# A change to a kernel

A Trainium2 kernel in Tile. Each change is traced through the code before it is run; then its result is given, and at the end why.

## The inputs

From the reference program:

~~~python
D_MODEL = 1024
BATCH = 1
SEQ = 256
DEPTH = 1
HEAD_DIM = 64
SB_HEADS = (D_MODEL // 2) // HEAD_DIM
DIFF_HEADS = (D_MODEL // 2) // (2 * HEAD_DIM)
SB_WIDTH = SB_HEADS * HEAD_DIM
DIFF_WIDTH = DIFF_HEADS * 2 * HEAD_DIM
MIX_WIDTH = SB_WIDTH + DIFF_WIDTH
IN_WIDTH = 3 * MIX_WIDTH
D_FF = -(-8 * D_MODEL // (3 * 256)) * 256
Q_BLOCK = 128
ROPE_THETA = 10000.0
NORM_EPS = 1e-6
SUBLN_EPS = 1e-5
DEPTH_2 = 2
N_Q_HEADS = 8
N_KV_HEADS = 2
Q_PER_KV = N_Q_HEADS // N_KV_HEADS
WINDOW = 128
ATTN_BLOCK = 128
ATTN_Q_WIDTH = N_Q_HEADS * HEAD_DIM
ATTN_KV_WIDTH = N_KV_HEADS * HEAD_DIM
N_RET_HEADS = 8
RET_KEY_DIM = 32
RET_VAL_DIM = 64
RET_CHUNK = 128
RET_QK_WIDTH = N_RET_HEADS * RET_KEY_DIM
RET_V_WIDTH = N_RET_HEADS * RET_VAL_DIM
D_FF_DENSE = 2816
N_EXPERTS = 8
TOP_K = 2
D_FF_EXPERT = 1408
N_DENSE_LAYERS = (DEPTH_2 + 1) // 2
N_MOE_LAYERS = DEPTH_2 // 2
IN_WIDTH_2 = sum(IN_SIZES)
DEEPNORM_ALPHA = (2 * DEPTH_2) ** 0.25
DEEPNORM_BETA = (8 * DEPTH_2) ** -0.25
def setup_inputs(seed=0):
    out = dict(first_inputs(seed))
    for name, value in second_inputs(seed + 1).items():
        if name != "x":
            out[name + "_2"] = value
    return out
def setup_inputs(seed=0):
    import zlib
    import numpy as np
    out = dict(_drawn_inputs(seed))
    spreads = {}
    factors = {'diff_q_norm_g': 4.317,
     'diff_k_norm_g': 5.42,
     'lambda_q1': 55.884,
     'lambda_k2': 2.822,
     'diff_subln_g': 4.792,
     'ffn_norm_g': 4.291,
     'ln_emb_g_2': 2.692,
     'ln_emb_b_2': 2.697,
     'b_gate_2': 52.355,
     'sink_logits_2': 61.75,
     'decay_fwd_2': 21.896,
     'decay_bwd_2': 22.016,
     'w_o_attn_2': 2.729,
     'router_b_2': 52.558}
    for name, (base, spread) in spreads.items():
        noise = np.random.default_rng([zlib.crc32(name.encode()), seed]).standard_normal(out[name].shape)
        drawn = base * np.exp(spread * noise) if base else spread * noise
        out[name] = jnp.asarray(drawn.astype(out[name].dtype))
    for name, factor in factors.items():
        out[name] = (out[name] * factor).astype(out[name].dtype)
    return out
~~~

## The kernel

This version passes the check below. Parts that the changes do not touch are left out, as marked.

~~~python
import math
from collections import deque
from itertools import cycle
from contextlib import ExitStack
import numpy as np
import concourse.bass as bass
import concourse.tile as tile
from concourse import mybir
from concourse._compat import with_exitstack
import concourse._compat as _compat
def _warn_once_fixed(msg, *args, **kwargs):
    kwargs.pop("level", None)
# ... lines 13 to 24 left out
P = 128
# ... lines 26 to 30 left out
NE = 8
NEG = -1.0e30
ALPHA = 4.0 ** 0.25
# ... lines 34 to 37 left out
PLACES = NE + 1 + MORE
KEEP = 3 * P
EXP_LN = "natural_log_exp_and_others"
YROW = [0] + [i * (P + 1) + 64 for i in range(1, NE)]
YROWS = YROW[-1] + P + 1
_C = {}
def _const_pack():
# ... lines 45 to 63 left out
    half = 32
    inv = (np.float32(10000.0) ** (-np.arange(half, dtype=np.float32) / np.float32(half))).astype(np.float32)
# ... lines 66 to 73 left out
    for n, a in cols.items():
# ... lines 75 to 77 left out
        arrs.append(a)
# ... lines 79 to 95 left out
class Weights:
    def __init__(self, b, plan):
        self.b, self.plan = b, plan
        self.pieces, self.where = [], []
        for i, (name, r0, kt, c0, n, perm, phase) in enumerate(plan or []):
            for k in range(0, kt, rows_of(n)):
                self.pieces.append((i, k, min(rows_of(n), kt - k), n, perm))
                self.where.append(phase)
# ... lines 104 to 108 left out
        self.raw, self.conv = {}, {}
# ... lines 110 to 113 left out
        self.arenas = [b.rawt]
        self.rp = 0, 0
        self.room = [max(1024, p[3]) for p in self.pieces]
        self.pos = {}
        self.at = 0
        self.dry = plan is None
        self.list = []
        self.ap = None
    def want(self, name, r0, kt, c0, n, perm=False):
        if self.dry:
            self.list.append((name, r0, kt, c0, n, perm, (self.b.nphase, self.b.extra, self.b.tail)))
            return [(min(rows_of(n), kt - k), Null(), Null()) for k in range(0, kt, rows_of(n))]
        out = []
        for k in range(0, kt, rows_of(n)):
# ... lines 128 to 131 left out
            h, l = self.conv.pop(self.used)
            out.append((kn, h, l))
# ... lines 134 to 137 left out
    def room_for(self):
        name, _, kt, _, n, _, _ = self.plan[self.nraw]
        m = kt * n if name[0][:3] == "moe" else 2048
        r, at = self.rp
        for _ in range(len(self.arenas) + 1):
            if at + m <= self.arenas[r].shape[-1]:
                break
            r, at = (r + 1) % len(self.arenas), 0
# ... lines 146 to 151 stand in the diff
        slot = self.room_for()
        self.rp = slot[0], slot[2]
        raw = self.arenas[slot[0]][:, slot[1]:slot[1] + kt * n].rearrange("p (k c) -> p k c", k=kt)
        w = self.ap(name)
        w = w[r0:r0 + kt * P, c0:c0 + n].rearrange("(k p) c -> p k c", p=P)
        step = 2 if i == 0 and len(self.plan) > 1 else kt
        for k in range(0, kt, step):
            self.b.nc.sync.dma_start(raw[:, k:k + step], w[:, k:k + step])
        self.raw[i] = raw, slot
        self.nraw += 1
    def convert(self):
# ... lines 163 to 166 left out
        src = self.raw[i][0][:, k:k + kn]
        if self.where[self.nconv] is None:
# ... lines 169 to 176 left out
        else:
            assert self.where[self.nconv] == self.b.nphase
            hi, lo = (self.b.tmp.tile([P, 2, 512], F32R, name="wx", tag="wx", bufs=2 * self.b.extra)
# ... lines 180 to 187 left out
        if perm:
            for j in range(kn):
                s = src[:, j].rearrange("p (g i d) -> p i g d", g=2, i=4)
                h, o = (v[:, j, :n].rearrange("p (i g d) -> p i g d", g=2, i=4) for v in (hi, lo))
                nc.scalar.activation(h, s, AF.Copy)
                nc.vector.tensor_sub(o, s, h)
        else:
            nc.scalar.activation(hi[:, :kn, :n], src, AF.Copy)
# ... lines 196 to 199 left out
        if not self.left[i]:
            self.raw.pop(i)
    def pump(self, first=False):
# ... lines 203 to 207 left out
        for _ in range(1 if self.nconv > self.used + 1 else 2):
# ... lines 209 to 212 left out
        while self.nraw < len(self.plan) and self.room_for():
            if self.b.place is None and isinstance(self.plan[self.nraw][0][1:][-1], str):
# ... lines 215 to 218 left out
        for _ in range(0 if self.dry else n):
            self.convert()
    def free(self):
        w = self.where[self.nconv]
        if w is not None and abs(w) != self.b.nphase:
# ... lines 224 to 226 left out
        if w is None:
# ... lines 228 to 232 left out
        at = self.at if self.at + m <= PIECES * 1024 else 0
        return at, at + m
    def clear(self, done):
        at, end = self.spot()
        return all(self.pos[i][1] <= at or self.pos[i][0] >= end
                   for i in range(done, self.nconv) if self.where[i] is None)
class Build:
    def __init__(self, tc, ctx, a, out, stop=None, start=None, plan=None):
        self.tc, self.nc, self.a, self.out = tc, tc.nc, a, out
        self.stop, self.start = stop, start
        pool = lambda name, bufs, **kw: ctx.enter_context(tc.tile_pool(name=name, bufs=bufs, **kw))
        self.const = pool("const", 1)
        self.rawt = pool("raw", 1).tile([P, RAW_BUFS * 2048], F32, name="raw")
# ... lines 246 to 254 left out
        self.W = Weights(self, plan)
        self.W.ap = self.weight
# ... lines 257 to 262 left out
    def weight(self, name):
        ap = self.a[name[0]]
        for i in name[1:]:
            if isinstance(i, str):
                if i not in self.regs:
                    t, j = self.place if i[0] == "p" else self.order, int(i[1:])
                    self.regs[i] = self.nc.sync.value_load(t[0:1, j:j + 1], min_val=0, max_val=NE - 1)
# ... lines 270 to 273 left out
    def phase(self, name, b4, b2, b1, extra=0, ahead=99, tail=0):
# ... lines 275 to 277 left out
        if self.tmp is not None:
            self.tmpcm.__exit__(None, None, None)
        self.tmpcm = self.tc.tile_pool(name=name, bufs=1, reuse_waits="tile")
        self.tmp = self.tmpcm.__enter__()
        self.nb = {"b4": b4, "b2": b2, "b1": b1}
    def spawn(self, g, delay=0):
        def late():
            for _ in range(delay):
                yield
            yield from g
        t = late()
        self.threads.append(t)
        return t
    def step(self):
        for t in list(self.threads):
            if next(t, "end") == "end":
# ... lines 294 to 314 left out
    def _b(self, shape, name, dt, tag, cap):
# ... lines 316 to 319 left out
        t = self.tmp.tile([P, cap], dt, name=name, tag=tag, bufs=self.nb[tag])
# ... lines 321 to 323 left out
    def b2(self, shape, name, dt=F32):
        return self._b(shape, name, dt, "b2", 512)
    def b1(self, shape, name, dt=F32):
        return self._b(shape, name, dt, "b1", 256)
    def vtile(self, name):
        return self.act.tile([P, D], F32, name=name, tag="vec", bufs=3)
# ... lines 330 to 335 left out
    def c(self, n, a=0, b=None):
# ... lines 337 to 339 left out
        return t[:, s + a:e if b is None else s + b]
    def xT_tiles(self, name="xT"):
        h = self.act.tile([P, KD, S], F32R, name=name + "h", tag="xTh", bufs=2)
        l = self.act.tile([P, KD, S], F32R, name=name + "l", tag="xTl", bufs=2)
        return h, l
    def nat_tiles(self, name):
        return [self.act.tile([P, D], F32, name=f"{name}{t}", tag="xnat", bufs=2) for t in range(2)]
# ... lines 347 to 357 left out
    def natural(self, name, c0, n, x, r0=0, kt=KD, k0=0, ps=None, start=True, stop=True, between=None,
                pieces=False, work=None):
        if ps is None:
# ... lines 361 to 421 left out
    def split(self, hi, lo, src, scale=None):
        nc = self.nc
        if scale is None:
            nc.scalar.activation(hi, src, AF.Copy)
            nc.vector.tensor_sub(lo, src, hi)
        else:
            nc.scalar.activation(hi, src, AF.Copy, scale=scale)
            nc.vector.scalar_tensor_tensor(lo, src, scale, hi, op0=OP.mult, op1=OP.subtract)
    def to_T(self, x, src, t, k0=0, nk=KD, scale=None, s0=0, late=None):
        ts = slice(t * P, (t + 1) * P)
        for g in range(0, nk, 4):
# ... lines 433 to 437 left out
            if late is None:
                self.split(hi, lo, ps, scale)
            else:
                self.nc.scalar.activation(hi, ps, AF.Copy)
                late.append(lambda a=(lo, ps, hi): self.nc.vector.tensor_sub(*a))
    def rstd(self, out, ms, eps, n=1):
        nc = self.nc
        nc.gpsimd.tensor_scalar(out, ms, eps, None, op0=OP.add)
        nc.gpsimd.tensor_tensor(out, out, self.mhalf[:, :n], op=OP.pow)
    def vec(self, src, name="vec", eng=None):
        t = self.vtile(name)
        (eng or self.nc.gpsimd).dma_start(t, src[None, :].to_broadcast([P, D]))
        return t
    def bcast(self, src, n, name):
        t = self.small.tile([P, n], F32, name=name, bufs=2)
        self.nc.gpsimd.dma_start(t, src[None, :].to_broadcast([P, n]))
        return t
    def rms_half(self, st, x, hf, dve=False):
        if hf == 0:
            st["ms"] = self.small.tile([P, 2], F32, name="ms")
            st["h"] = self.vtile("h")
        sl = slice(hf * 512, (hf + 1) * 512)
        if dve:
            self.nc.vector.scalar_tensor_tensor(st["h"][:, sl], x[:, sl], 1.0 / 1024.0, x[:, sl], op0=OP.mult,
                                                op1=OP.mult, accum_out=st["ms"][:, hf:hf + 1])
        else:
            self.nc.scalar.activation(st["h"][:, sl], x[:, sl], AF.Square, scale=1.0 / 32.0,
                                      accum_out=st["ms"][:, hf:hf + 1])
    def rms_apply(self, st, x, g):
        nc = self.nc
        ms, h = st["ms"], st["h"]
        rs = self.small.tile([P, 1], F32, name="rs")
        nc.gpsimd.tensor_scalar(rs, ms[:, 0:1], ms[:, 1:2], 1e-6, op0=OP.add, op1=OP.add)
        nc.gpsimd.tensor_tensor(rs, rs, self.mhalf[:, :1], op=OP.pow)
        for i in range(2):
            sl = slice(i * 512, (i + 1) * 512)
            nc.vector.scalar_tensor_tensor(h[:, sl], x[:, sl], rs, g[i] if isinstance(g, list) else g[:, sl],
                                           op0=OP.mult, op1=OP.mult)
        return h
    def ln_half(self, st, x, hf):
        if hf == 0:
            st["st"] = self.small.tile([P, 2, 6], F32, name="lnst")
        self.nc.vector.bn_stats(st["st"][:, hf], x[:, hf * 512:(hf + 1) * 512])
    def ln_stats(self, st):
        mv = self.small.tile([P, 2], F32, name="lnmv")
        self.nc.vector.bn_aggr(mv, st["st"])
        rs = self.small.tile([P, 1], F32, name="rs")
        self.rstd(rs, mv[:, 1:2], 1e-5)
        return mv, rs
    def ln_apply(self, st, x, g, b, o=None, store=None):
        nc = self.nc
        mv, rs = st["mv"] if "mv" in st else self.ln_stats(st)
        o = x if o is None else o
        for i in range(2):
            sl = slice(i * 512, (i + 1) * 512)
            nc.vector.scalar_tensor_tensor(o[:, sl], x[:, sl], mv[:, 0:1], g[:, sl], op0=OP.subtract, op1=OP.mult)
            nc.vector.scalar_tensor_tensor(o[:, sl], o[:, sl], rs, b[:, sl], op0=OP.mult, op1=OP.add)
            if store:
                store(sl, o[:, sl])
    def residual(self, x, scale, ln):
        vecs, st = [], [{}, {}]
        def finish(t, hf=None, ps=None):
            if t is None:
                if ln:
                    vecs.extend(self.vec(v) for v in ln)
                return
            if hf is None:
                if ln:
                    self.ln_apply(st[t], x[t], *vecs)
                return
            sl = slice(hf * 512, (hf + 1) * 512)
            if scale == 1.0:
                self.nc.vector.tensor_add(x[t][:, sl], x[t][:, sl], ps)
            else:
                self.nc.vector.scalar_tensor_tensor(x[t][:, sl], x[t][:, sl], scale, ps, op0=OP.mult, op1=OP.add)
            if ln:
                self.ln_half(st[t], x[t], hf)
        return finish
    def transition(self, gen, acc, finish, T):
        W = self.W
        for t, hf in gen:
            late = []
# ... lines 520 to 531 left out
        W.budget = 0 if T else None
    def setup(self):
# ... lines 534 to 537 left out
        for hf in range(2):
            sl = slice(hf * 512, (hf + 1) * 512)
# ... lines 540 to 586 left out
        for hf in range(2):
# ... lines 588 to 596 left out
    def swiglu_dense(self, xT, T, w1, w3, w2, finish, nextT):
# ... lines 598 to 605 left out
        acc = hT = None
        chunks = [(0, 512), (512, 512), (1024, 256)] + [(c, 512) for c in range(1280, DFF, 512)]
        for i, (c0, n) in enumerate(chunks):
# ... lines 609 to 621 left out
            if i:
# ... lines 623 to 625 left out
                if acc is None:
                    acc = self.accs()
# ... lines 628 to 667 left out
    def block1(self):
# ... lines 669 to 680 left out
        for t in range(2):
            st = {}
# ... lines 683 to 697 left out
        self.W.budget = 0
# ... lines 699 to 727 left out
        acc = self.accs()
        for _ in self.down(wo, acc, 0, 512, [v[:, 0:4] for v in mixT], True, False):
# ... lines 730 to 732 left out
        st, h2 = [{}, {}], {}
        xT2 = self.xT_tiles()
        def finish(t, hf=None, ps=None):
            if hf is None:
                h2[t] = self.rms_apply(st[t], x[t], g2)
                return
            sl = slice(hf * 512, (hf + 1) * 512)
            nc.vector.tensor_add(x[t][:, sl], x[t][:, sl], ps)
            self.rms_half(st[t], x[t], hf)
# ... lines 742 to 753 left out
        def T(t, late=None):
# ... lines 755 to 763 left out
        nc.scalar.activation(sq, ps, AF.Square, scale=0.125)
# ... lines 765 to 800 left out
        nc.scalar.activation(ab, ab, AF.Exp, scale=-1.0)
# ... lines 802 to 828 left out
        for _ in range(3 * t):
# ... lines 830 to 881 left out
        nc.scalar.activation(sq, o, AF.Square, scale=128.0 ** -0.5)
# ... lines 883 to 892 left out
    def log_sigmoid(self, x, shape, name):
# ... lines 894 to 896 left out
        nc.scalar.activation(e, e, AF.Exp, scale=-1.0)
# ... lines 898 to 901 left out
    def decays(self, l):
        lgs = []
        for nm in ("decay_bwd_2", "decay_fwd_2"):
# ... lines 905 to 907 left out
            lgs.append(lg)
            yield
        self.lgs = lgs
    def mixer(self, l, xT, T, finish, nextT):
# ... lines 912 to 917 left out
        tD = self.spawn(self.decays(l), 1)
# ... lines 919 to 923 left out
        for t in range(2):
            pv = ps[t].rearrange("p (h d) -> p h d", h=8)
            mu = self.small.tile([P, 8], F32, name="rvmu")
            nc.vector.tensor_reduce(mu, pv, axis=AX.X, op=OP.add)
# ... lines 928 to 930 left out
            rv.append(v)
# ... lines 932 to 934 left out
        for j in range(2):
            sl = slice(2 * j, 2 * j + 2)
            self.split(aq[0][up, sl], aq[2][up, sl], ps[j][up], 0.125)
            self.split(aq[2][dn, sl], aq[1][dn, sl], ps[j][dn], 0.125)
# ... lines 939 to 950 left out
        tw = [self.spawn(self.windowed(t, aq, ak, sink, yT), 1 + 2 * t) for t in range(2)]
# ... lines 952 to 956 left out
        nc.scalar.activation(self.av, tp, AF.Copy)
# ... lines 958 to 972 left out
        def ret_gate(i):
            d = "fb"[i]
            ps = self.natural(w, 1792 + 512 * i, 512, xT)
            for t in range(2):
                sg[d, t] = self.b2([512], "sg" + d)
                nc.scalar.activation(sg[d, t], ps[t], AF.Copy)
# ... lines 979 to 981 left out
        tr = self.spawn(self.retention(tD, rq, rk, rv, sg, yT), 1)
# ... lines 983 to 991 left out
        def gated(j, name, y):
            nc.scalar.activation(gate[j], gate[j], AF.Tanh, scale=0.5)
            ps = self.transposed((name, l), j % 2 * 512, 512, y, kt=4)
            for i in range(2):
                g = gate[j][:, 2 * i:2 * i + 2]
                nc.vector.scalar_tensor_tensor(g, g, 1.0, ps[i], op0=OP.add, op1=OP.mult)
        merge_gate(2)
        for hf in range(2):
# ... lines 1000 to 1003 left out
        for hf in range(2):
# ... lines 1005 to 1007 left out
            for i in range(2):
                nc.vector.tensor_add(cut(gate[hf], i), cut(gate[hf], i), cut(gate[2 + hf], i))
                nc.scalar.activation(cut(hi, i), cut(gate[hf], i), AF.Copy, scale=0.5)
# ... lines 1011 to 1013 left out
        acc = self.accs()
        for _ in self.down(("w_out_2", l), acc, 0, 512, [v[:, 0:4] for v in mT], True, False):
            pass
        finish(None)
        self.transition(self.down(("w_out_2", l), acc, 512, 512, [v[:, 4:8] for v in mT], False, True),
                        acc, finish, nextT)
    def beside(self, dst, src):
        self.nc.sync.dma_start(dst.bitcast(F32), src.bitcast(F32))
    def pairs(self, ps, scale, twice):
        nc = self.nc
        hi = self.b4([4, S], "rp", F32R)
        lo = self.b4([4, S], "rp", F32R) if twice else self.b2([2, S], "rp", F32R)
        hi, lo = ([v[:, 2 * i:2 * i + 2] for i in range(n)] for v, n in ((hi, 2), (lo, 1 + twice)))
        nc.scalar.activation(hi[0], ps, AF.Copy, scale=scale)
        nc.scalar.activation(hi[1], hi[0], AF.Copy)
        nc.vector.scalar_tensor_tensor(lo[0], ps, scale, hi[0], op0=OP.mult, op1=OP.subtract)
# ... lines 1030 to 1039 left out
    def windowed(self, t, aq, ak, sink, yT):
# ... lines 1041 to 1046 left out
        for g in range(2):
            e.append(self.b4([4, S], "we"))
            for i0 in range(0, 4, 2):
# ... lines 1050 to 1053 left out
                for i in range(2):
                    slope = 2.0 ** (-8.0 * (4 * g + i0 + i + 1) / 8.0)
                    nc.vector.scalar_tensor_tensor(e[g][:, i0 + i], dist, -slope, s[:, i],
                                                   op0=OP.mult, op1=OP.add)
# ... lines 1058 to 1090 left out
        for i in range(4):
# ... lines 1092 to 1097 left out
            nc.scalar.activation(pT, tp, AF.Copy)
# ... lines 1099 to 1105 left out
    def retention(self, tD, rq, rk, rv, sg, yT):
# ... lines 1107 to 1111 left out
        for hg in range(2):
# ... lines 1113 to 1124 left out
            for h4 in range(4):
# ... lines 1126 to 1128 left out
                for i, d in enumerate("bf"):
                    nc.scalar.activation(T[:, i], self.c("dist_" + d), AF.Exp, scale=self.lgs[i][:, h:h + 1])
# ... lines 1131 to 1146 left out
            tails.append(self.spawn(self.ret_tail(hg, y, sg, yT), 1))
        while any(t in self.threads for t in tails):
            yield
    def ret_tail(self, hg, y, sg, yT):
        nc = self.nc
        ns = []
        for t in range(2):
            sq = self.b2([8, 64], "rsq")
            yv = y[t].rearrange("p a b d -> p (a b) d")
            nc.scalar.activation(sq, yv, AF.Square, scale=0.125)
            ms = self.small.tile([P, 8], F32, name="rms_")
            nc.vector.tensor_reduce(ms, sq, axis=AX.X, op=OP.add)
            rs = self.small.tile([P, 8], F32, name="rrs")
            self.rstd(rs, ms, 1e-5, 8)
            ns.append((yv, rs))
# ... lines 1162 to 1171 left out
        sl = slice(hg * 256, (hg + 1) * 256)
        for t in range(2):
            nf = ns[t].rearrange("p (a b) d -> p a (b d)", a=2)
            for i, d in enumerate("fb"):
                nc.vector.tensor_mul(nf[:, i], nf[:, i], sg[d, t][:, sl])
            res.append(self.b1([256], "rres"))
# ... lines 1178 to 1183 left out
    def route_setup(self):
        nc, a = self.nc, self.a
        rw, self.rw = (self.small.tile([P, KD, n * NE], d, name="rw", tag=f"rw{n}", bufs=1)
                       for n, d in ((1, F32), (2, F32R)))
        nc.gpsimd.dma_start(rw, a["router_w_2"][0].rearrange("(k p) e -> p k e", p=P))
        self.split(self.rw[:, :, :NE], self.rw[:, :, NE:], rw)
        self.W.wide[("moe_w1_2", 0, 0), 0] = self.rw
        self.rb = self.bcast(a["router_b_2"][0], NE, "rb")
        r = self.small.tile([P, 33, NE], F32, name="route", bufs=1)
# ... lines 1193 to 1197 left out
    def route_top(self, t, ps):
        nc = self.nc
        iota8 = self.c("iota")[:, :NE]
        lg, v, fx, o1, o2, e = (self.rt[:, 6 + 6 * t + i] for i in range(6))
        nc.scalar.activation(lg, ps, AF.Copy)
# ... lines 1203 to 1212 left out
    def route_gate(self, t):
        nc = self.nc
        v, o1, o2, e = self.top[t]
        nc.scalar.activation(e[:, 1:2], e[:, 0:1], AF.Tanh, scale=0.5)
        for i, o in ((0, o1), (1, o2)):
            nc.gpsimd.tensor_scalar(e[:, 2 + i:3 + i], e[:, 1:2], i - 0.5, 0.5, op0=OP.mult, op1=OP.add)
            nc.gpsimd.tensor_scalar(o, o, e[:, 2 + i:3 + i], None, op0=OP.mult)
        nc.gpsimd.tensor_add(self.gate[:, t], o1, o2)
    def route_rank(self):
# ... lines 1222 to 1224 left out
        rp = self.bank([3, NE], "rk")
        k = dict(skip_group_check=True)
        before, ones = self.c("before"), self.c("ones")
        mm(rp[:, 0], before, sel[:, 0], start=True, stop=True, **k)
        mm(rp[:, 1], ones, sel[:, 0], start=False, stop=False, **k)
        mm(rp[:, 1], before, sel[:, 1], start=False, stop=True, **k)
        mm(rp[:, 2], ones, sel[:, 0], start=False, stop=False, **k)
        mm(rp[:, 2], ones, sel[:, 1], start=False, stop=True, **k)
        nc.vector.scalar_tensor_tensor(self.rank, rp[:, 0:2], 1.0, sel, op0=OP.add, op1=OP.mult)
        nc.vector.tensor_scalar(self.rank, self.rank, -1.0, None, op0=OP.add)
        nc.vector.tensor_copy(self.rt[:, 18], rp[:, 2])
    def route_places(self):
        nc = self.nc
        gp = nc.gpsimd
        iota8 = self.c("iota")[:, :NE]
        keep = lambda shape, name, dt=F32: self.small.tile(shape, dt, name=name, bufs=1)
        key, ks = self.rt[:, 19], self.rt[:, 20]
# ... lines 1242 to 1247 stand in the diff
        self.place = keep([P, NE], "place", I32)
        gp.tensor_copy(self.place, io)
        yield
        pf = self.rt[:, 21]
        gp.tensor_copy(pf, io)
        src = self.rt[:, 28:33]
        gp.tensor_copy(src[:, 0:4], self.rt[:, 0:4])
        gp.tensor_copy(src[:, 4], self.rt[:, 18])
        oh = keep([P, NE, NE], "oh")
        rows = lambda v: v[:, None].to_broadcast([P, NE, NE])
        nc.vector.tensor_tensor(oh, rows(iota8), pf[:, :, None].to_broadcast([P, NE, NE]), op=OP.is_equal)
# ... lines 1259 to 1264 left out
        for t in range(2):
            gp.tensor_scalar(pg[:, 5 + t], self.c("ones")[:, :PLACES], tok, float(t * P), op0=OP.mult, op1=OP.add)
        tmp = keep([P, NE, NE], "ptmp")
        for i in range(5):
            gp.tensor_mul(tmp, oh, rows(src[:, i]))
            nc.vector.tensor_reduce(pg[:, i, :NE], tmp, axis=AX.X, op=OP.add)
            yield
# ... lines 1272 to 1278 stand in the diff
        self.yrow = keep([P, 2, 2], "yrow", I32)
        for t in range(2):
            v, has = keep([P, NE], f"yv{t}"), keep([P, NE], f"yhas{t}")
            gp.tensor_scalar(v, self.prank[:, t, :NE], float(P), None, op0=OP.min)
            gp.tensor_scalar(v[:, 0:1], self.prank[:, t, 0:1], float(P + 64), None, op0=OP.min)
            gp.tensor_scalar(has, self.prank[:, t, :NE], 0.0, None, op0=OP.is_ge)
            gp.tensor_add(v, v, base)
            gp.tensor_mul(v, v, has)
            nc.vector.max(has, v)
            yield
            gp.tensor_scalar(self.yrow[:, t], has[:, 0:2], -1.0, None, op0=OP.add)
# ... lines 1290 to 1292 left out
        gp.tensor_sub(left, pg[:, 4, :NE], room)
        gp.tensor_scalar(left, left, 8.0, 7.0, op0=OP.mult, op1=OP.add)
        gp.tensor_sub(left, left, iota8)
        nc.vector.max(ks, left)
        io = keep([P, NE], "io2", mybir.dt.uint32)
# ... lines 1298 to 1302 left out
        nc.vector.tensor_reduce(no, ks, axis=AX.X, op=OP.add)
        self.order = keep([P, MORE + 1], "order", I32)
        gp.tensor_copy(self.order[:, MORE:], no)
        of = keep([P, MORE], "of")
        for i in range(2):
            gp.tensor_copy(src[:, i], pg[:, i, :NE])
            gp.tensor_sub(src[:, 2 + i], pg[:, 2 + i, :NE], room)
        gp.tensor_copy(src[:, 4], pf)
        for r in range(MORE):
            yield
            gp.tensor_scalar(left, iota8, o[:, r:r + 1], None, op0=OP.is_equal)
            gp.tensor_mul(tmp[:, 0:5], src, left[:, None].to_broadcast([P, 5, NE]))
            nc.vector.tensor_reduce(pg[:, 0:4, NE + 1 + r], tmp[:, 0:4], axis=AX.X, op=OP.add)
            nc.vector.tensor_reduce(of[:, r:r + 1], tmp[:, 4], axis=AX.X, op=OP.add)
        gp.tensor_copy(self.order[:, :MORE], of)
    def slots(self, rank, half=False):
        Pm = self.b1([2, P], "Pm")
        for t in range(2):
            self.nc.gpsimd.tensor_scalar(Pm[:, t], self.iota64 if half else self.c("iota"), rank[t], None,
                                         op0=OP.is_equal)
        return Pm
    def gather(self, x, rank, gate, out, half=False, Pm=None):
        nc = self.nc
        mm = nc.tensor.matmul
        first = Pm is not None
        if not first:
            Pm = self.slots(rank, half)
            yield
            yield
        xh, xl = self.xslot(), None if half else self.xslot()
        w = 64 if half else P
        for k0 in range(0, KD, 4):
# ... lines 1335 to 1342 left out
            self.split(xh[:, ks, :w], xh[:, ks, 64:] if half else xl[:, ks], ps)
            yield
        PT = self.b1([S], "PT", F32R)
        g = self.small.tile([P, 1], F32, name="gslot", bufs=3)
        out.append(((xh, xl), PT, g, half))
# ... lines 1348 to 1356 left out
        nc.scalar.activation(PT, tp.rearrange("p a b -> p (a b)"), AF.Copy)
    def fetch(self, j, out, slot, half=False, back=False):
        nc = self.nc
        mm = nc.tensor.matmul
        Pm = self.slots([self.prank[:, t, j:j + 1] for t in range(2)], half)
# ... lines 1362 to 1367 left out
        if back:
            PT = self.tmp.tile([P, S], F32R, name="PTb", tag="PTb", bufs=2)
# ... lines 1370 to 1373 left out
        g = self.small.tile([P, 1], F32, name="gback" if back else "gslot", bufs=2 if back else 3)
        ix = self.small.tile([P, 1], I32, name="islot", bufs=2)
        nc.vector.tensor_copy(ix, gp[:, 1:2])
        nc.vector.tensor_copy(g, gp[:, 0:1])
        if back:
            nc.scalar.activation(PT, tp.rearrange("p a b -> p (a b)"), AF.Copy)
        w = 64 if half else P
# ... lines 1381 to 1383 left out
        for _ in range(10):
            yield
        xh, xl = slot(), None if half else slot()
        for k0 in range(0, KD, 4):
# ... lines 1388 to 1392 left out
            self.split(xh[:, ks, :w], xh[:, ks, 64:] if half else xl[:, ks], ps)
        out.append(((xh, xl), PT, g, half))
    def rows_at(self, ix):
        return ix if self.W.dry else bass.IndirectOffsetOnAxis(ap=ix, axis=0)
    def mm_block(self, out, x, wh, wl, start, stop):
        if x[1] is None:
# ... lines 1399 to 1402 left out
    def turned(self, half, h, n, out):
        nc = self.nc
        nk = n // P
        if half:
# ... lines 1407 to 1418 left out
            out.extend((t[:, k].rearrange("p a b -> p (a b)"), None) for k in range(nk))
# ... lines 1420 to 1426 left out
        out.extend((th[:, k], tl[:, k]) for k in range(nk))
    def evict(self, half, p, r, m):
        r.append(self.b2([m], "sg"))
        self.nc.scalar.activation(r[0], p, AF.Copy if half else AF.Silu)
    def evict2(self, half, p, r, m):
        if half:
            r.append(self.b2([m], "su"))
            self.nc.scalar.activation(r[1], p, AF.Copy)
        else:
            self.nc.vector.tensor_mul(r[0], p, r[0])
    def back(self, half, g, p, r0, hf):
        nc = self.nc
        sl = slice(hf * 512, (hf + 1) * 512)
        y = self.b2([512], "y")
        nc.scalar.activation(y, p, AF.Copy, scale=g)
        if half:
            nc.scalar.dma_start(self.yd[r0:r0 + 64, sl], y[:64])
            nc.gpsimd.dma_start(self.yd[r0:r0 + 64, sl], y[64:], accum_op=OP.add)
        else:
            nc.scalar.dma_start(self.yd[r0:r0 + P, sl], y)
# ... lines 1447 to 1452 left out
    def whole(self, W, blk, w1, w3, w2, r0, fill, hT0=None):
        x, _, gate, half = blk
        c0 = FFE % 512 if hT0 else 0
        cols = [(c, min(512, FFE - c)) for c in range(c0, FFE, 512)]
        rate = 0.1 if half else 0.0
        def behind():
# ... lines 1459 to 1463 left out
            fill(rate)
        def rows(w, ps):
            for k in range(KD):
                (_, wh, wl), = W.want(w, k * P, 1, c0, FFE - c0)
                for p, (c, m) in zip(ps, cols):
                    self.mm_block(p, [v if v is None else v[:, k] for v in x], wh[:, 0, c - c0:c - c0 + m],
# ... lines 1470 to 1473 left out
        fill(1)
        h = [[] for _ in cols]
        for p, r, (_, m) in zip(ps, h, cols):
            self.evict(half, p, r, m)
        hT = []
        if hT0:
            th = hT0()
            hT = [tuple(v[:, k] for v in th) for k in range(c0 // P)]
        ps = [self.bank([m], "u") for _, m in cols]
# ... lines 1483 to 1489 stand in the diff
            for hf in range(2):
                sl = slice(hf * 512, (hf + 1) * 512)
                self.mm_block(acc[hf], hT[k], wh[:, 0, sl], wl[:, 0, sl], k == 0, k == FFE // P - 1)
            behind()
        self.pending.extend(lambda hf=hf: self.back(half, gate, acc[hf], r0, hf) for hf in range(2))
    def beside_experts(self, W, blks, w1, w3, w2, ys):
        cols = [(c, min(512, FFE - c)) for c in range(0, FFE, 512)]
        hT = [[] for _ in blks]
        def up(w, name, c, m):
            ps = [self.bank([m], name) for _ in blks]
            for k in range(0, KD, 2):
                (_, wh, wl), = W.want(w, k * P, 2, c, m)
                for (x, *_), p in zip(blks, ps):
                    for j in range(2):
                        self.mm_block(p, [v if v is None else v[:, k + j] for v in x], wh[:, j], wl[:, j],
                                      k + j == 0, k + j == KD - 1)
                W.done()
                self.tick(0)
                yield
            return ps
        def parts(p, i):
            yh, yl = self.b2([512], "yh", F32R), self.b2([512], "yl", F32R)
            g = blks[i][2]
            self.nc.scalar.activation(yh, p, AF.Copy, scale=g)
            self.nc.vector.scalar_tensor_tensor(yl, p, g, yh, op0=OP.mult, op1=OP.subtract)
            ys[-1][i] = yh, yl
        for c, m in cols:
            ps = yield from up(w1, "g", c, m)
            h = [[] for _ in blks]
            for (_, _, _, half), p, r in zip(blks, ps, h):
                self.evict(half, p, r, m)
            ps = yield from up(w3, "u", c, m)
            for blk, p, r, t in zip(blks, ps, h, hT):
# ... lines 1523 to 1526 left out
        for hf in range(2):
            acc = [self.bank([512], "eacc") for _ in blks]
            ys.append([None] * len(blks))
            def down(i, k, piece):
                kn, wh, wl = piece
                for j in range(kn):
                    self.mm_block(acc[i], hT[i][k + j], wh[:, j], wl[:, j], k + j == 0, k + j == n - 1)
# ... lines 1534 to 1536 left out
                for i in range(len(blks)):
                    down(i, k, piece)
                W.done()
                self.tick(0)
                yield
            if not hf:
                for i in range(len(blks)):
                    parts(acc[i], i)
                yield
        ks = range(last, n, 2)
        ps = [W.want(w2, k * P, min(2, n - k), 512, 512)[0] for k in ks]
        for i in reversed(range(len(blks))):
            for k, piece in zip(ks, ps):
                down(i, k, piece)
            parts(acc[i], i)
            yield
        W.done(len(ps))
    def expert(self, W, blks, w1, w3, w2, hT0=None, todo=()):
        nc = self.nc
        nb = len(blks)
        n = FFE % 512
        chunks = [(0, n)] + [(c, 512) for c in range(n, FFE, 512)]
        if not hT0:
            chunks = [(c, min(512, FFE - c)) for c in range(0, FFE, 512)]
        hT = []
        def mm(out, x, wh, wl, start, stop):
            if x[1] is None:
# ... lines 1564 to 1567 left out
        def up(w, c0, n, name, then=None):
            ps = [self.bank([n], name) for _ in blks]
            k0 = 0
            for g in range(0, KD, 4):
                for kn, wh, wl in W.want(w, g * P, 4, c0, n):
                    for i, (x, _, _, _) in enumerate(blks):
                        for k in range(kn):
                            kk = k0 + k
                            mm(ps[i], [v if v is None else v[:, kk] for v in x], wh[:, k], wl[:, k],
# ... lines 1577 to 1585 left out
        def turn(n):
            nk = n // P
            out = []
            for i in range(nb):
                if blks[i][3]:
# ... lines 1591 to 1600 left out
                    out.append([(t[:, k].rearrange("p a b -> p (a b)"), None) for k in range(nk)])
# ... lines 1602 to 1607 left out
                out.append([(th[:, k], tl[:, k]) for k in range(nk)])
            hT.append(out)
        def down(acc, hf, j):
# ... lines 1611 to 1613 left out
            if hf and j == len(chunks) - 1:
                for i in range(nb):
                    for p, (kn, wh, wl) in enumerate(ps_):
                        for k in range(kn):
                            kk = 2 * p + k
                            mm(acc[i], hT[j][i][kk], wh[:, k], wl[:, k], False, kk == n // P - 1)
# ... lines 1620 to 1623 left out
                    rows(acc, i)
                self.tick(kn / 4)
                return
            for kn, wh, wl in ps_:
                for i in range(nb):
                    for k in range(kn):
                        kk = c0 // P + k0 + k
                        mm(acc[i], hT[j][i][k0 + k], wh[:, k], wl[:, k], kk == 0, kk == FFE // P - 1)
                k0 += kn
                W.done()
                if j == len(chunks) - 1 and k0 == n // P:
                    for i in range(nb):
                        rows(acc, i)
                self.tick(nb * kn / 4)
        def rows(acc, i):
            yh, yl = self.b2([512], "yh", F32R), self.b2([512], "yl", F32R)
            g = blks[i][2]
            nc.scalar.activation(yh, acc[i], AF.Copy, scale=g)
            nc.vector.scalar_tensor_tensor(yl, acc[i], g, yh, op0=OP.mult, op1=OP.subtract)
            ys.append((yh, yl))
        h = None
        for j, (c0, n) in enumerate(chunks):
# ... lines 1646 to 1648 left out
            for v, blk in zip(up(w1, c0, n, "g"), blks):
                s.append([self.b2([n], "sg")])
                nc.scalar.activation(s[-1][0], v, AF.Copy if blk[3] else AF.Silu)
            if h:
                turn(chunks[j - 1][1])
            elif hT0:
                hT.append([[tuple(v[:, k] for v in p) for k in range(chunks[0][1] // P)] for p in [hT0()]])
# ... lines 1656 to 1658 left out
            def mul(ps):
                for v, r, blk in zip(ps, h, blks):
                    if blk[3]:
                        r.append(self.b2([n], "su"))
                        nc.scalar.activation(r[1], v, AF.Copy)
# ... lines 1664 to 1666 left out
        ys = []
        for hf in range(2):
            acc = [self.bank([512], "eacc") for _ in blks]
            for j in range(len(chunks)):
                down(acc, hf, j)
                if hf == 0 and j == 0:
                    turn(n)
                if hf == 1 and j == 0:
                    yield ys
        yield ys
    def combine(self, t, hf, blks, ys, comb, first, last):
        if first:
            comb[t][hf] = self.bank([512], "comb")
        for i, (_, PT, _, _) in enumerate(blks):
            for j, part in enumerate(ys[i]):
                self.nc.tensor.matmul(comb[t][hf], PT[:, t * P:(t + 1) * P], part,
                                      start=(first and i == 0 and j == 0),
                                      stop=(last and i == len(blks) - 1 and j == 1), skip_group_check=True)
    def moe(self, x, xT, T):
        nc, a = self.nc, self.a
        self.phase("moe", 0, 22, 5)
        self.W.arenas.append(self.cpack[:, :2048])
        names = ("moe_w1_2", "moe_w3_2", "moe_w2_2")
        columns = lambda v, j: [v[:, t, j:j + 1] for t in range(2)]
        order = [4, 1, 5, 2, 6, 3]
        self.iota64, self.ident2 = (self.tmp.tile([P, n], F32, name="half", tag=f"half{n}", bufs=1)
                                    for n in (P, 64))
        for i in range(2):
            nc.gpsimd.tensor_copy(self.iota64[:, i * 64:(i + 1) * 64], self.c("iota")[:, :64])
        nc.gpsimd.tensor_add(self.ident2, self.ident[:, :64], self.ident[:, 64:])
        xs = [v[:, :, i * P:(i + 1) * P] for v in self.xT_tiles("xg") for i in range(2)]
        xs += [self.tmp.tile([P, KD, P], F32R, name="xs", tag=f"xs{i}", bufs=1) for i in range(2)]
        xs, big = cycle(xs[:3]), cycle(xs[3:])
        self.xslot = lambda: next(xs)
        got, Pm = [], []
        def route():
            self.route_rank()
            Pm.append(self.slots(columns(self.rank, 0)))
            for t in range(2):
                self.route_gate(t)
            self.W.budget = None
            yield
            self.spawn(self.route_places())
            yield from self.gather(x, None, columns(self.gate, 0), got, Pm=Pm[0])
# ... lines 1711 to 1714 left out
                nc.gpsimd.dma_start(self.xd[t * P:(t + 1) * P], x[t])
        n0 = FFE % 512
        g = [self.bank([n0 + NE], "nat") for _ in range(2)]
        self.natural((names[0], 0, 0), 0, n0, xT, ps=g, between=between)
        self.route_top(1, g[1][:, n0:])
        self.spawn(route())
        hs = [self.b2([n0], "sg") for _ in range(2)]
        for t in range(2):
# ... lines 1723 to 1729 stand in the diff
        for t in range(2):
            nc.vector.tensor_mul(hs[t], u[t], hs[t])
        def hT0():
            n = n0 // P
            hT = (self.b2([n, P], "hTh", F32R), self.b2([n, P], "hTl", F32R))
            ps = self.bank([n, P], "hg")
            for k in range(n):
                for t in range(2):
# ... lines 1738 to 1741 left out
        blk = {0: got[0]}
        comb, st = [[None, None], [None, None]], [{}, {}]
        halves = [(t, hf) for t in range(2) for hf in range(2)]
        def add(t, hf):
            sl = slice(hf * 512, (hf + 1) * 512)
            nc.vector.tensor_add(x2[t][:, sl], x2[t][:, sl], comb[t][hf])
        def late(js, got, slot, delay=0):
            while not self.placed:
                yield
            for _ in range(delay):
                yield
            gens = [self.fetch(j, got, slot, half=3 <= j <= NE, back=j in (0, NE)) for j in js]
            while gens:
                gens = [v for v in gens if next(v, "end") != "end"]
                yield
# ... lines 1757 to 1763 stand in the diff
            if v == "hold":
                hold.append(1)
            return v != "end"
        def fill(n):
            if not side and mine and tb not in self.threads:
                side.append(self.beside_experts(self.W, mine, *[(n, 0, "p0") for n in names], ys))
            credit[0] = min(credit[0] + n, 2.0)
            while side and not hold and credit[0] >= 1:
# ... lines 1772 to 1780 stand in the diff
            if i + 1 < len(order):
                tg = self.spawn(late(order[i + 1:i + 2], gots[i + 1], self.xslot))
            self.whole(self.W, gots[i][0], *[(n, 0, f"p{j}") for n in names], YROW[j], fill)
        while not hold:
            if self.pending:
                self.pending.popleft()()
# ... lines 1787 to 1793 stand in the diff
            for i in range(2):
                nc.gpsimd.indirect_dma_start(
                    out=(x2, outs)[i][t], out_offset=None, in_=self.yd[:, :],
                    in_offset=self.rows_at(self.yrow[:, t, i:i + 1]),
                    **({} if i else {"compute_op": OP.add}))
        def first_half():
            for hf in range(2):
                sl = slice(hf * 512, (hf + 1) * 512)
                for t in range(2):
                    nc.vector.tensor_add(x2[t][:, sl], x2[t][:, sl], outs[t][:, sl])
            for t in range(2):
                add(t, 0)
                self.ln_half(st[t], x2[t], 0)
        n = 0
        while beside():
            n += 1
            if n == 8:
                for t in range(2):
# ... lines 1812 to 1828 stand in the diff
            def further(r):
                with self.tc.If(nover > r):
                    got = []
                    j = NE + 1 + r
                    for _ in self.gather(x, columns(self.prank, j), columns(self.pgate, j), got):
# ... lines 1834 to 1849 stand in the diff
        x = self.x
        ln = lambda n, l: [a[f"{n}_{v}_2"][l] for v in "gb"]
        if self.start:
            self.nextx(x)
            if self.start == "b1":
                vecs = [self.vec(a[f"ln_emb_{v}_2"]) for v in "gb"]
                for t in range(2):
                    st = {}
                    for i in range(2):
                        self.ln_half(st, x[t], i)
                    self.ln_apply(st, x[t], *vecs)
            self.nextT(0)
        for l in range(2):
# ... lines 1863 to 1865 left out
            else:
# ... lines 1867 to 1869 left out
                self.mixer(l, xT, T, self.residual(x, ALPHA, ln("ln1", l)), None if stop else self.nextT)
# ... lines 1871 to 1873 left out
            if l == 0:
                stop = self.stop == f"out{l}"
                self.nextx(x)
                self.swiglu_dense(xT, T, ("ffn_w1_2", 0), ("ffn_w3_2", 0), ("ffn_w2_2", 0),
                                  self.residual(x, ALPHA, ln("ln2", l)), None if stop else self.nextT)
# ... lines 1879 to 1884 left out
    def store(self):
        for t in range(2 if self.x else 0):
            for hf in range(2):
                sl = slice(hf * 512, (hf + 1) * 512)
                self.nc.sync.dma_start(self.out[0, t * P:(t + 1) * P, sl], self.x[t][:, sl])
        self.tmpcm.__exit__(None, None, None)
    def run(self):
# ... lines 1892 to 1906 left out
def weight_plan(**kw):
    n = Null()
    b = Build(n, n, n, n, **kw)
    b.run()
    return b.W.list
@with_exitstack
def program(ctx, tc, a, out, **kw):
    Build(tc, ctx, a, out, plan=weight_plan(**kw), **kw).run()
# ... lines 1915 to 1933 left out
~~~

## The check

Each version is built for the chip and then run in the instruction-level simulator with its race detector on. The run must end, and the outputs must be finite and agree with the reference within bounds. A version can fail by a data race, a semaphore race, a deadlock, NaN or inf, wrong values, a read of memory that it has not written, or a refusal by the build. The simulator fills memory that was never written with NaN and refuses most reads of bytes that still belong to an earlier tile. Tile gives a tile its slot at its first write; tiles of one tag take their slots in the order in which the code first writes them, while other ready work may be reordered; a deadlock over slots is found when the kernel is built.

## Change 1, to the kernel above

~~~diff
--- before.py
+++ after.py
@@ -146,6 +146,10 @@
         if any(v[0] == r and v[1] < at + m and at < v[2] for _, v in self.raw.values()):
             return None
         return r, at, at + m
+    def drop(self):
+        self.arenas.pop()
+        if self.rp[0] == len(self.arenas):
+            self.rp = 0, 0
     def load(self):
         i = self.nraw
         name, r0, kt, c0, n, _, _ = self.plan[i]
@@ -1242,6 +1246,8 @@
         gp.tensor_scalar(key, self.rt[:, 18], 8.0, 7.0, op0=OP.mult, op1=OP.add)
         gp.tensor_sub(key, key, iota8)
         gp.memset(key[:, 0:1], -1.0)
+        for _ in range(2):
+            yield
         nc.vector.max(ks, key)
         io = keep([P, NE], "io", mybir.dt.uint32)
         nc.vector.max_index(io, ks, key)
@@ -1272,7 +1278,8 @@
         gp.tensor_copy(pg[:, 0:2, NE], pg[:, 0:2, 0])
         gp.tensor_scalar(pg[:, 2:4, NE], pg[:, 2:4, 0], -128.0, None, op0=OP.add)
         self.placed = True
-        yield
+        for _ in range(60):
+            yield
         base = keep([P, NE], "ybase")
         gp.tensor_scalar(base, iota8, float(P + 1), 65.0, op0=OP.mult, op1=OP.add)
         gp.memset(base[:, 0:1], 1.0)
@@ -1483,7 +1490,7 @@
         rows(w3, ps)
         fill(1)
         for _ in self.turns(blk, ps, h, [m for _, m in cols], hT):
-            fill(0.45)
+            fill(0.5 if half else 0.3)
         acc = [self.bank([512], "eacc") for _ in range(2)]
         for k in range(FFE // P):
             (_, wh, wl), = W.want(w2, k * P, 1, 0, D)
@@ -1723,7 +1730,7 @@
             nc.scalar.activation(hs[t], g[t][:, :n0], AF.Silu)
         u = self.natural((names[1], 0, 0), 0, n0, xT, work=0.5)
         raw = [self.act.tile([P, 2048], F32, name="rawt", tag=tag, bufs=2) for tag in ("xTh", "xTl")]
-        self.W.arenas.append(raw[0])
+        self.W.arenas.extend(raw)
         x2 = [raw[1][:, t * D:(t + 1) * D] for t in range(2)]
         while not got:
             self.tick()
@@ -1757,7 +1764,7 @@
         gots = [[] for _ in order]
         mine, ys = [], []
         tg = self.spawn(late(order[:1], gots[0], self.xslot))
-        tb = self.spawn(late([0, NE], mine, lambda: next(big), 8))
+        tb = self.spawn(late([0, NE], mine, lambda: next(big), 16))
         side, credit, hold = [], [0.0], []
         def beside():
             v = next(side[0], "end")
@@ -1772,9 +1779,12 @@
                 credit[0] -= 1
                 beside()
         self.whole(self.W, blk[0], *[(n, 0, 0) for n in names], YROW[NE - 1], fill, hT0=hT0)
-        for t in range(2):
-            nc.scalar.activation(x2[t], x[t], AF.Copy, scale=ALPHA)
         for i, j in enumerate(order):
+            if i == len(order) - 1:
+                self.W.drop()
+                for t in range(2):
+                    nc.scalar.activation(x2[t], x[t], AF.Copy, scale=ALPHA)
+                g, b = (self.vec(a[f"ln2_{v}_2"][1]) for v in "gb")
             while tg in self.threads:
                 self.tick(0)
                 self.step()
@@ -1787,7 +1797,6 @@
             beside()
         while self.pending:
             self.pending.popleft()()
-        g, b = (self.vec(a[f"ln2_{v}_2"][1]) for v in "gb")
         out = self.act.tile([P, 2048], F32, name="ln", tag="xTh", bufs=2)
         outs = [out[:, t * D:(t + 1) * D] for t in range(2)]
         for t in range(2):
@@ -1812,17 +1821,6 @@
                     self.combine(t, 0, mine, ys[0], comb, True, True)
             if n == 11:
                 first_half()
-        for t in range(2):
-            self.combine(t, 1, mine, ys[1], comb, True, True)
-            add(t, 1)
-            self.ln_half(st[t], x2[t], 1)
-        def finish():
-            for t in range(2):
-                st[t]["mv"] = self.ln_stats(st[t])
-            for t in range(2):
-                self.ln_apply(st[t], x2[t], g, b, outs[t],
-                              lambda sl, v: nc.sync.dma_start(self.out[0, t * P:(t + 1) * P, sl], v))
-        finish()
         if not self.W.dry:
             nover = nc.values_load(self.order[0:1, MORE:MORE + 1], min_val=0, max_val=MORE)
             self.xslot = lambda: next(big)
@@ -1834,16 +1832,24 @@
                         pass
                     run = self.expert(Immediate(self), got, *[(n, 0, f"o{r}") for n in names])
                     for _ in range(3):
-                        ys = next(run)
+                        more = next(run)
                     for t, hf in halves:
-                        self.combine(t, hf, got, ys[hf:hf + 1], comb, True, True)
+                        self.combine(t, hf, got, more[hf:hf + 1], comb, True, True)
                         add(t, hf)
-                        nc.vector.bn_stats(st[t]["st"][:, hf], x2[t][:, hf * 512:(hf + 1) * 512])
+                        if hf == 0:
+                            nc.vector.bn_stats(st[t]["st"][:, 0], x2[t][:, :512])
                     if r + 1 < MORE:
                         further(r + 1)
-                    if r == 0:
-                        finish()
             further(0)
+        for t in range(2):
+            self.combine(t, 1, mine, ys[1], comb, True, True)
+            add(t, 1)
+            self.ln_half(st[t], x2[t], 1)
+        for t in range(2):
+            st[t]["mv"] = self.ln_stats(st[t])
+        for t in range(2):
+            self.ln_apply(st[t], x2[t], g, b, outs[t],
+                          lambda sl, v: nc.sync.dma_start(self.out[0, t * P:(t + 1) * P, sl], v))
         self.x = None
     def block2(self):
         nc, a = self.nc, self.a
~~~

### Trace

1. The hunks, in order.
 - `Weights.drop`: pops the last arena and resets `rp` if it points there.
 - `route_places`: two yields before `nc.vector.max(ks, key)`, and 60 yields instead of 1 after `self.placed = True`.
 - `whole`: the fill rate in `turns` becomes 0.5 or 0.3 instead of 0.45.
 - `moe`: both `raw` tiles (tags xTh and xTl, [128, 2048] F32) become weight arenas; before, only `raw[0]` was.
 - `tb` is spawned with delay 16 instead of 8.
 - The write `x2[t] = ALPHA * x[t]` moves from after the first `whole` to the start of the last trip over `order`, after `self.W.drop()`. `g, b` (tag vec, bufs 3) move there too.
 - The second-half combine and the final layer norm move after the overflow `If`. Inside it, `ys` becomes `more` and only half 0 gets its `bn_stats` redone.

2. The two yields before `max`. `key` is `rt[:, 19]` and `ks` is `rt[:, 20]`. `route_top` writes rows `6 + 6 * t + i`, so 6 to 17, and `route_rank` writes row 18. No printed writer touches 19 or 20 in between, so the delay postpones `self.place`, on which `pump` makes the expert loads wait, and `placed`, and `late` spins on `while not self.placed`.

3. The 60 yields. Could `self.yrow` or `self.order` be read before they exist? `yrow` is read after the last `whole`, in the `indirect_dma_start`. Each `whole` wants 8 + 8 pieces through `rows` and 11 in the w2 loop, so 27 pieces. After the first `whole`, six more give 162. If each piece steps the threads about once, roughly 60 + 2 + MORE steps finish long before the gather. The body of `tick` is left out, so this is likely rather than closed. `pg` columns up to NE are complete before `placed`, and the later code writes columns from NE + 1, so `late` reads settled data.

4. Names. `g` was the list of PSUM banks, and `g[t][:, :n0]` is consumed when `hs` is made, well before the rebind. `hT0` runs in the first `whole`, also before it. `vec` holds 3 slots; `g` and `b` take two, and no other vec tile appears in the printed part of `moe`. This one closes.

5. The overflow `If` now comes before the use of `ys[1]`.
 - `further` binds `more`, so the outer `ys` is intact.
 - `ys[1]` is two pairs `yh, yl`, 4 tiles of tag b2, live across the block. `self.phase("moe", 0, 22, 5)` gives 22 slots. One full expert block writes per chunk an `sg` and, if its turned pair is also b2, two more: 3 × 3 = 9, plus 4 row parts, 13 in all. 13 + 4 = 17 fits in 22, slots coming from a free pool as tiles are released.
 - `PT` of `mine` sits in tag PTb, because `back=j in (0, NE)`, so the block's b1 tiles do not displace it.

6. Statistics across that move. `first_half` adds `outs` to both halves, adds `comb[t][0]` and runs `ln_half(..., 0)`, which creates `st[t]["st"]`. In the `If`, half 0 is added to and its `bn_stats` redone; half 1 is added to only. Afterwards `add(t, 1)` and `ln_half(st[t], x2[t], 1)` see the full sum, whether or not the block ran. `comb[t][1]` is a fresh bank with `first=True`. The sums are correct.

7. The arenas. At the drop, `arenas` is `[rawt, cpack[:, :2048], raw[0], raw[1]]`, and `raw[1]` is index 3. `x2` is `raw[1][:, t * D:(t + 1) * D]`, so the two activations overwrite all 2048 columns. Is any weight loaded into index 3 and not yet converted at that point?
 - `load` stores `self.raw[i] = raw, slot`, and `convert` reads `src = self.raw[i][0][:, k:k + kn]`. The entry goes only at `self.raw.pop(i)`, once every piece of it is converted.
 - `drop` neither inspects `self.raw` nor converts anything. It only prevents new placements.

8. The ring by hand. The loader runs `while self.nraw < len(self.plan) and self.room_for()`, so it fills whatever room exists. w1 and w3 pieces take 1 × 1408 columns (1024 in the first `whole`), w2 pieces 1024, `mine`'s pieces 2 × 512 = 1024, 2 × 384 = 768 or, at the last row of w2, 512.
 - First trip: with `rp` past the room in index 2, the next 1408 goes to index 3 at 0:1408. The one after does not fit (2816 > 2048), so `r` wraps to 0.
 - Middle trip: when `room_for` returns None, the next spot is held by an old entry. The live entries then run from that spot all the way round the ring to `rp`, so index 3 is inside the live stretch.
 - At the drop: five of the six experts are done, and the plan still holds the 27 pieces of j = 3 and the tail of `mine`'s pieces. The loader has no shortage of work.
 - Index 3 is empty only if its own entry was the one just converted and no load has followed.

9. Does anything else empty it? The preceding statement is `self.whole(...)` for j = 6, whose last acts are `behind()` and `self.pending.extend(...)`. `tick(0)` and `self.step()` come after the overwrite. Lines of `pump` around the load loop are left out and could stop early loading; the printed condition on `place` no longer applies, since `place` is set. Nothing printed ties the drop to an empty index 3.

10. Consequence if it is occupied. Tile tracks the DMA into `raw[1]`, then the activation, then the later conversion, all in the order they were traced, on one tile. So the activation waits for the load, and the conversion waits for the activation and reads `ALPHA * x` as weight rows. These are finite and written, and ordered, so there is no race and no NaN. In a dense product every column depends on those rows, so the tokens using that weight come out wrong. If the conversion comes first in the trace, nothing is lost.

11. The tag behind `raw[1]`. xTl has 2 slots: `xg`'s low half and the block's xT low half. `raw[1]` gets a slot at its first write, once one is free, and the last product on xT, `self.natural((names[1], ...))`, is traced before that allocation. Its first write is now a weight DMA, which waits for the release of the tile whose slot it takes. This one is sound.

12. Weighing. The `If` reordering, the names and the slots hold on the printed lines. The riskiest new access is the write of `x2` over an arena whose loaded weights `drop` does not drain. A loader that keeps the ring full makes a pending piece there the usual state, and the result would be finite wrong weights for j = 3 or for `mine`. The remaining chance of a pass is that index 3 happens to be empty at that deterministic point, or that an unprinted limit keeps it so. The forecast is wrong values.

Verdict before the run: it gives wrong values (chance of passing: 36 in 100).

### Result

The version deadlocked.

~~~text
DeadlockException: Deadlock detected!
Tile sg_11778 (needed by I-11698, BassTileConditionalBlock from kernel.py::1828) is waiting for a slot of tag 'b2' of pool 'moe' (bufs=22); only 4 of that tag's slots are held (by yh_11667, yh_11680, yl_11668, yl_11681), but this control-flow block can't start until as many are free as its body uses.
If the tiles on a line above must be live at the same time, raise bufs= for their tag or give some of them another tag.
  line 1936, in kernel: with tile.TileContext(nc) as tc:
~~~

## Trying a fix

The block at line 1828, the overflow `If`, cannot start. Tag b2 of pool moe has 22 slots, and `yh_11667`, `yl_11668`, `yh_11680` and `yl_11681` hold 4. Thus 18 are free and the body asks for more. Step 5 counted 13 for one `expert`, but `further(r + 1)` nests inside the same `If`; two likely ask for 26, all 22 slots. The four are `ys[1]`: the change moved their last reader, `self.combine(t, 1, mine, ys[1], ...)`, behind the `If`, so the block waits for releases that come after it. Putting the reader first frees them; more slots would need uncounted SBUF. Only sum and combine move; statistics and norm stay behind. Separately, steps 7 to 10 leave `drop` undrained, so it moves one trip earlier.

~~~diff
--- before.py
+++ after.py
@@ -1781,6 +1781,7 @@
         self.whole(self.W, blk[0], *[(n, 0, 0) for n in names], YROW[NE - 1], fill, hT0=hT0)
         for i, j in enumerate(order):
+            if i == len(order) - 2:
+                self.W.drop()
             if i == len(order) - 1:
-                self.W.drop()
                 for t in range(2):
                     nc.scalar.activation(x2[t], x[t], AF.Copy, scale=ALPHA)
@@ -1822,4 +1823,7 @@
             if n == 11:
                 first_half()
+        for t in range(2):
+            self.combine(t, 1, mine, ys[1], comb, True, True)
+            add(t, 1)
         if not self.W.dry:
             nover = nc.values_load(self.order[0:1, MORE:MORE + 1], min_val=0, max_val=MORE)
@@ -1843,6 +1847,4 @@
             further(0)
         for t in range(2):
-            self.combine(t, 1, mine, ys[1], comb, True, True)
-            add(t, 1)
             self.ln_half(st[t], x2[t], 1)
         for t in range(2):
~~~

All four tiles are read before the `If`, so all 22 slots can come free, as in the passing kernel. The block still adds to both halves before the one norm. Closing the arena a trip early lets 27 wanted pieces pass before `x2` overwrites it, which likely empties it, since the left-out `RAW_BUFS` sets the ring's length. The remaining risk is a second tag held across the block, or a later fault that the build error hid. Chance of passing: 80 in 100.

The patched version passed the check.

The pass confirms that the block can start once `ys[1]` is read before it: a cure, though not run on a chip. "Two likely ask for 26" guesses at left-out lines; the failure and this pass put the need at 19 to 22 slots. The combine loses its place after the block, and the fourth arena one trip of prefetch. The earlier `drop` is unproven alone. The message also offers another tag, which `parts` could give, but the SBUF left for a new one is not printed.

## Why change 1 failed

The message gives the deciding rule here: this control-flow block can't start until as many slots of tag b2 are free as its body uses. Tiles whose last reader is kept behind the block stay held while it waits, so neither can go first. Before the change the second-half combine stood in front of the `If`, and nothing of tag b2 was held across it.

On a chip. The build stops while the instructions are being ordered, so no program exists and nothing reaches a chip.

The trace in hindsight. Step 5 reached the place and closed it wrongly: "13 + 4 = 17 fits in 22, slots coming from a free pool as tiles are released." It counted one round alone and let slots come free while the block runs. It did not follow `if r + 1 < MORE:` into the `If`, and did not ask what the whole block needs before it starts. What lifts the need from 13 to at least 19 is not printed: the value of `MORE` and the body of `Immediate` are left out, so the nested rounds are only the likely source.

Listing the b2 tiles live across the `If`, and holding the slots left against the whole body with its nested rounds, would have brought this deadlock into view. Step 12 repeated the false result when it said that the `If` reordering and the slots hold on the printed lines.

The forecast instead rested on steps 7 to 10, that `x2` overwrites an undrained arena. No run shows that fault, since the build stopped first. Step 8 treated an occupied index 3 as the usual state without fixing `rp` at the drop. The patched version calls `drop` one trip earlier, so its pass does not tell whether the later call would have lost weights.

To carry over. When a change leaves tiles that a Tile control-flow block, such as an `If`, does not use held across it, subtract all the slots that they hold from their tag's `bufs` and compare the rest with the number of slots that the block's body uses, nested blocks included, because the block waits for that many before it starts.
